# A change to a kernel

A Trainium2 kernel in raw Bass. Each change is traced through the code before it is run; then its result is given, and at the end why.

## The inputs

From the reference program:

~~~python
D_MODEL = 1024
BATCH = 1
SEQ = 256
DEPTH = 2
CTX_LEN = 256
GRID_W = 64
N_BRANCH = 4
BRANCH_W = D_MODEL // 2
RET_HEADS = 4
RET_DH = BRANCH_W // RET_HEADS
RET_CHUNK = 128
SC_KERNEL = 3
CF_KERNEL = 31
ATT_HEADS = 8
ATT_KV_HEADS = 2
ATT_DH = BRANCH_W // ATT_HEADS
ATT_KV_W = ATT_KV_HEADS * ATT_DH
ATT_BLOCK = 128
WINDOW = 128
ROPE_BASE = 10000.0
ROPE_AXIS_FREQS = ATT_DH // 4
EPS = 1e-6
NEG_INF = -1e30
IN_NAMES = ('ret_q', 'ret_k', 'ret_v', 'ret_z',
            'sc_b', 'sc_c', 'sc_x', 'sc_z',
            'cf_glu', 'cf_z',
            'att_q', 'att_k', 'att_v', 'att_z',
            'merge_gates')
IN_SIZES = (BRANCH_W, BRANCH_W, BRANCH_W, BRANCH_W,
            BRANCH_W, BRANCH_W, BRANCH_W, BRANCH_W,
            2 * BRANCH_W, BRANCH_W,
            BRANCH_W, ATT_KV_W, ATT_KV_W, BRANCH_W,
            N_BRANCH * D_MODEL)
IN_TOTAL = sum(IN_SIZES)
N_MIXERS = 2
N_A = (DEPTH + 1) // 2
N_B = DEPTH // 2
D_RNN = D_MODEL
RG_BLOCKS = 4
def setup_inputs(seed=0):
    out = dict(first_inputs(seed))
    for name, value in second_inputs(seed + 1).items():
        if name != "x":
            out[name + "_2"] = value
    return out
def setup_inputs(seed=0):
    import zlib
    import numpy as np
    out = dict(_drawn_inputs(seed))
    spreads = {}
    factors = {'cf_conv_b': 6.894,
     'cf_ln_b': 8.0,
     'att_sink': 8.0,
     'ffn_conv_b_2': 7.082,
     'rg_conv_b_2': 4.303,
     'rg_ba_2': 48.635,
     'rg_bx_2': 22.341,
     'gla_b_alpha_2': 8.0}
    for name, (base, spread) in spreads.items():
        noise = np.random.default_rng([zlib.crc32(name.encode()), seed]).standard_normal(out[name].shape)
        drawn = base * np.exp(spread * noise) if base else spread * noise
        out[name] = jnp.asarray(drawn.astype(out[name].dtype))
    for name, factor in factors.items():
        out[name] = (out[name] * factor).astype(out[name].dtype)
    return out
~~~

## The kernel

This version passes the check below. Parts that the changes do not touch are left out, as marked.

~~~python
from contextlib import ExitStack
import numpy as np
import concourse.bass as bass
from concourse import mybir
F32 = mybir.dt.float32
F32R = mybir.dt.float32r
ACT = mybir.ActivationFunctionType
ALU = mybir.AluOpType
AX_X = mybir.AxisListType.X
P = 128
D = 1024
KT = D // P
S = 256
ST = S // P
BW = 512
BT = BW // P
HEADS = 4
# ... lines 18 to 37 left out
LATE_N = S + 2
# ... lines 39 to 42 left out
IN_COL = dict(ret_q=0, ret_k=512, ret_v=1024, ret_z=1536, sc_b=2048, sc_c=2560, sc_x=3072, sc_z=3584,
              cf_a=4096, cf_g=4608, cf_z=5120, att_q=5632, att_kv=6144, att_z=6400, gates=6912)
BRANCHES = dict(ret=0, sc=1, cf=2, att=3)
MERGE_ORDER = ("sc", "ret", "att", "cf")
PARAMS = dict(norm_w=2 * 8, gn_w=2 * 4, sc_w=2 * 4 * SC_K, cf_w=2 * 4 * CF_K, cf_b=2 * 4, ln_w=2 * 4, ln_b=2 * 4,
# ... lines 48 to 50 left out
TABLES = dict(ident=P, ones=P, k_pos=4, eps=1, eps2=1, turn=P, band=2 * P, cos=S, sin=S, ahead=2 * S, behind=2 * S, q_pos=2 * S)
EARLY = 2 * P + 6
START = 4
MOD_SLOTS = 4
# ... lines 55 to 57 left out
def offsets(sizes):
    at, out = 0, {}
    for name, n in sizes.items():
        out[name] = (at, n)
        at += n
    return out, at
PARAM_AT, N_PARAM = offsets(PARAMS)
TABLE_AT, N_TABLE = offsets(TABLES)
# ... lines 66 to 78 left out
def program(nc, io, counts):
    ctx = ExitStack()
    with ctx:
# ... lines 82 to 85 left out
        counts = counts or dict(tensor=None, vector=None, scalar=None)
        tensor = Steps(sem("tensor_done"), counts["tensor"])
        vector = Steps(sem("vector_done"), counts["vector"])
# ... lines 89 to 100 left out
        mod_landed = [sem(f"mod_landed{i}") for i in range(MOD_SLOTS)]
# ... lines 102 to 111 left out
        g_hi, g_lo = (h[:, :, 0:LATE_N] for h in h_parts)
        in_hi, in_lo = (h_hi, h_hi), (h_lo, h_lo)
        w_parts = [sbuf(n, PARTS * KT * P, F32R)[:].rearrange("p (u t n) -> p u t n", u=PARTS, t=KT) for n in ("w_hi", "w_lo")]
        w_hi, w_lo = ([w[:, i] for i in range(PARTS)] for w in w_parts)
        def param(name, *dims):
            at, n = PARAM_AT[name]
            ap = params[:, at:at + n]
            if len(dims) == 1:
                return ap.rearrange("p (a b) -> p a b", a=dims[0])
            if len(dims) == 2:
                return ap.rearrange("p (a b c) -> p a b c", a=dims[0], b=dims[1])
            if len(dims) == 3:
                return ap.rearrange("p (a b c d) -> p a b c d", a=dims[0], b=dims[1], c=dims[2])
            return ap
        def table(name):
            at, n = TABLE_AT[name]
            return tables[:, at:at + n]
        ident, ones, turn = table("ident"), table("ones"), table("turn")
        ones_pp = ones
        eps = table("eps")
        shapes_at = TABLE_AT["cos"][0]
        shapes = tables[:, shapes_at:shapes_at + 2 * D]
        c_rows = shapes.rearrange("p (v n) -> p v n", v=2)
        at = TABLE_AT["ahead"][0]
        level = tables[:, at:at + LATE]
        gla_a = tables[0:16, at + LATE:at + LATE + 512]
        arena_cols = 18704
        with nc.sbuf_tensor("arena", [P, arena_cols], F32) as arena:
            pass
        arena_r = sbuf("arena_r", arena_cols, F32R)
        def carve(at, *dims):
            n = int(np.prod(dims))
            assert at + n <= arena_cols, (at, dims)
            ap = arena[:, at:at + n]
            if len(dims) == 2:
                return ap.rearrange("p (a b) -> p a b", a=dims[0])
            if len(dims) == 3:
                return ap.rearrange("p (a b c) -> p a b c", a=dims[0], b=dims[1])
            if len(dims) == 4:
                return ap.rearrange("p (a b c d) -> p a b c d", a=dims[0], b=dims[1], c=dims[2])
            return ap
        cx = carve(0, BT, 2, S + 2), carve(0, BT, 1, S + 2)
# ... lines 154 to 187 stand in the diff
            return att_o[:, n, S:2 * S]
# ... lines 189 to 195 stand in the diff
        yT = carve(0, KT, S)
        xb_pad = carve(4096, KT, S + RG_K - 1)
        xc, gel, rr, tt_, ix, a2 = (carve(6168 + 2048 * i, KT, S) for i in range(6))
        lv = carve(0, 8, GLA_H * S)
        gla_o = carve(4096, ST, D)
        gq, gk, la, le, gg = (carve(8192 + 1024 * i, GLA_H, S) for i in range(5))
        lprod, lsum = carve(10240, len(LEVELS), HALF), carve(10240 + LATE, HALF)
        r_sil = carve(11264, ST, D)
        gv = carve(13312, ST, D)
        attT = carve(15360, GLA_H, ST, S)
        gqf, gkf = carve(8192, GLA_H * S), carve(8192 + 1024, GLA_H * S)
        zT, scan_one = carve(17408, S), carve(17664, S)
        head_sums, head_dev, head_inv = (carve(17664 + 8 * i, 8) for i in range(3))
        ff_act = carve(4096, FT, S)
        ff_hi, ff_lo = (arena_r[:, c:c + (FT - 2 * KT) * S].rearrange("p (t s) -> p t s", s=S)
                        for c in (9728, 9728 + (FT - 2 * KT) * S))
        def ff_part(h, n):
            if n >= 2 * KT:
                return (ff_hi if h is h_hi else ff_lo)[:, n - 2 * KT, :]
            return h[:, n, S:2 * S] if n < KT else h[:, n - KT, 0:S]
# ... lines 216 to 220 left out
        c2_row = sbuf("c2_row", D)[:]
# ... lines 222 to 259 left out
        row_diag, fin_row = c2_row, carve(2048, D)
# ... lines 261 to 300 left out
        def section(l, name, i, run):
            tiles = (f"att_k {l}", f"att_v {l}") if name == "att_kv" else [f"{name} {l}.{2 * i + j}" for j in range(2)]
# ... lines 303 to 307 left out
                if w_units[v][2] != "rg late" or w_units[i][2] == "rg late":
                    u = v
            return u
        pairs = KT // 2 * len(MERGE_ORDER)
        mods = [("mod", 0, c) for c in range(16, 24)] + [("mod", 1, c) for c in range(24)]
        adas = [("ada", l, c) for l in range(2) for c in range(48)]
        def take_blocks(blocks, n):
            taken, blocks[:] = blocks[:n], blocks[n:]
            return taken
        mod_plan = {}
        for i, n in enumerate(IN_MODS):
            mod_plan[IN_STAGE, i] = take_blocks(adas, n)
        for pair in range(1, pairs):
            mod_plan[0, pair] = take_blocks(mods, 3 if pair < 4 else 2 if pair < pairs - 1 else 1) + \
                take_blocks(adas, 1 if pair < 4 else 3 if pair < pairs - 1 else 0)
        for n in range(KT // 2 - 1):
            mod_plan[0, pairs + n] = take_blocks(adas, 4)
        for pair in range(1, pairs):
            mod_plan[1, pair] = take_blocks(adas, 2 if pair >= KT // 2 else 0)
        assert not mods and not adas, (len(mods), len(adas))
# ... lines 328 to 334 stand in the diff
        for l in range(2):
            run = f"in {l}"
            for i in range(2):
                section(l, "sc_c", i, run)
                section(l, "sc_x", i, run)
            for i in range(2):
                section(l, "cf_g", i, run)
                section(l, "cf_a", i, run)
            for a in ("ret_q", "ret_k", "ret_v", "att_q"):
                for i in range(2):
                    section(l, a, i, run)
            section(l, "att_kv", 0, run)
            for n in ("sc_b", "sc_z"):
                for i in range(2):
                    section(l, n, i, run)
            run = f"merge {l}"
            def gate_slab(b, i):
                split_cols(f"w gate {l}.{b}.{i}", [f"gate {l}.{b}.{2 * i + j}" for j in range(2)], io["w_in"][l],
                           IN_COL["gates"] + D * BRANCHES[b] + 256 * i, run)
            for a in ("ret_z", "att_z"):
# ... lines 355 to 383 left out
        def rg_slab(nm, i):
            split_cols(f"w {nm} {i}", [f"{nm} {2 * i + j}" for j in range(2)], io["rg_w_in_2"][0],
                       256 * i + (D if nm == "rgx" else 0), "rg")
# ... lines 387 to 411 left out
        def side_tiles(l):
# ... lines 413 to 421 left out
            return names[:first], dict(zip(mid, names[first:])), in_step
        def start_slot(i):
            return carve(SLAB * i, KT, 256)
        def start_blocks(i):
            return carve(SLAB * i, 2, D)
# ... lines 427 to 434 left out
        def _(pe):
            state_ = dict(bank=0, layer=0)
# ... lines 437 to 461 left out
            def unit(name):
                u = unit_of[name]
                pe.wait_ge(*scalar.did(f"hi {u}"))
                pe.wait_ge(*vector.did(f"lo {u}"))
# ... lines 466 to 470 left out
            def three_products(out, ws, k, hi, lo, start, stop):
                pe.matmul(out, ws[0][:, k, :], hi, start=start, stop=False)
                pe.matmul(out, ws[0][:, k, :], lo, start=False, stop=False)
                return pe.matmul(out, ws[1][:, k, :], hi, start=False, stop=stop)
            def both_parts(name):
                def ready(k):
                    pe.wait_ge(*scalar.did(f"hi {name}.{k}"))
                    pe.wait_ge(*vector.did(f"lo {name}.{k}"))
                return ready
            def project(name, n, hi=tokens(in_hi), lo=tokens(in_lo), ready=None, tiles=KT):
                if ready:
                    w = unit(name)
                    out = open_bank(name)
                    for k in range(tiles):
                        ready(k)
                        m = three_products(out[:, 0:n], w, k, hi(k, n), lo(k, n), k == 0, k == tiles - 1)
                else:
# ... lines 488 to 493 left out
                    for k in range(tiles):
                        pe.matmul(out[:, 0:n], w[0][:, k, :], lo(k, n), start=False, stop=False)
                    pe.wait_ge(*vector.did(f"lo {u}"))
# ... lines 497 to 499 left out
            def project_group(names, n, ready, hi=tokens(in_hi), lo=tokens(in_lo), before=None, behind=0):
                opened = {}
                def products(name, k):
# ... lines 503 to 505 left out
                    m = three_products(out[:, 0:n], w, k, hi(k, n), lo(k, n), k == 0, k == KT - 1)
# ... lines 507 to 556 left out
            for l in range(2):
# ... lines 558 to 583 left out
                else:
# ... lines 585 to 589 left out
                    pe.wait_ge(*vector.did("shift lo n1 1"))
                    project_group(todo[:GROUP], LATE_N, both_parts("x1"), *late, before=last_sum)
                    for name in todo[GROUP:LATE_IN]:
                        project(name, LATE_N, *late)
                    for name in todo[LATE_IN:]:
                        project(name, S, ready=both_parts("n1 1") if name == todo[LATE_IN] else None)
                for n in range(BT):
                    project(f"ret_q {l}.{n}", nx)
                for n in range(BT):
                    project(f"ret_k {l}.{n}", 2 * S, ready=both_parts("n1 1 ctx") if l and n == 0 else None)
                for n in range(BT):
                    project(f"ret_v {l}.{n}", 2 * S)
                    if n:
                        turn_tokens(f"ret_v {l}.{n - 1}", act_t[(n - 1) % 2], 2 * ST)
                for n in range(BT):
                    project(f"att_q {l}.{n}", nx)
                    if n == 0:
                        turn_tokens(f"ret_v {l}.{BT - 1}", act_t[(BT - 1) % 2], 2 * ST)
                project(f"att_k {l}", 2 * S)
                project(f"att_v {l}", 2 * S)
                first, in_ret, in_step = side_tiles(l)
                for name in first:
                    project(name, nx)
                    if name == first[0]:
                        turn_tokens(f"att_v {l}", act_t[0], 2 * ST)
                for t in range(ST):
                    out = open_bank(f"kT {l}.{t}")
                    for hd in range(HEADS):
                        pe.wait_ge(*scalar.did(f"ret_k {l}.{hd}"))
                        m = pe.transpose(out[:, P * hd:P * hd + P], ret_k[:, hd, S + P * t:S + P * t + P], ident)
                    m.then_inc(*tensor.does(f"filled kT {l}.{t}"))
                for t in range(BT + 1):
                    src = att_q[:, t, 0:S] if t < BT else att_k[:, 0:S]
                    pe.wait_ge(*scalar.did(f"att_q {l}.{t}" if t < BT else f"att_k {l}"))
# ... lines 624 to 626 left out
                pe.wait_ge(*scalar.did(f"ret_v {l}.{BT - 1}"))
                for hd in range(HEADS):
                    out = open_bank(f"state {l}.{hd}")
                    for d in range(2):
                        pe.wait_ge(*vector.did(f"k_wt {l}.{ST - 1}.{d}"))
                        for t in range(ST):
                            m = pe.matmul(out[:, P * d:P * d + P], k_wt[d][:, t, hd, :],
                                          ret_v[:, ST + t, P * hd:P * hd + P], start=t == 0, stop=t == ST - 1)
                    m.then_inc(*tensor.does(f"filled state {l}.{hd}"))
                units = [(hd, g) for hd in range(HEADS) for g in groups]
                def ret_scores(hd, g):
                    name = f"rs {l}.{hd}.{g}"
                    pe.wait_ge(*scalar.did(f"ret_q {l}.{hd}"))
                    out = open_bank(name)
                    for j in range(ST):
                        m = pe.matmul(out[:, S * j:S * j + S], ret_k[:, hd, S * g + P * j:S * g + P * j + P],
                                      ret_q[:, hd, S * g:S * g + S], start=True, stop=True)
                    m.then_inc(*tensor.does("filled " + name))
                def ret_out(hd, g):
# ... lines 646 to 649 left out
                    if g == 0:
                        pe.wait_ge(*scalar.did(f"state {l}.{hd}"))
                        pe.wait_ge(*vector.did(f"q_wt {l}.{hd}"))
                    for t in range(ST):
                        rows = out[:, P * t:P * t + P]
                        for j in range(ST):
                            m = pe.matmul(rows, p_t[:, S * j + P * t:S * j + P * t + P],
                                          ret_v[:, ST * g + j, P * hd:P * hd + P], start=j == 0, stop=g == 1 and j == ST - 1)
                        for d in range(2 if g == 0 else 0):
                            m = pe.matmul(rows, dve_t[hd % 2][:, S * d + P * t:S * d + P * t + P], state[:, hd, d, :],
# ... lines 660 to 670 left out
                att = [(g, t, q) for g in groups for t in range(BT) for q in range(ST)]
                def att_scores(i):
                    g, t, q = att[i]
                    keys = 0 if g == 0 else S
                    for s in range(2):
                        name = f"as {l}.{i}.{s}"
                        rows = slice(64 * s, 64 * s + 64)
                        k_src = att_k if s == t // 2 else att_ks
                        out = open_bank(name)
                        pe.matmul(out[:, 0:2 * S - keys], att_q[rows, t, S * g + P * q:S * g + P * q + P],
                                  k_src[rows, keys:2 * S], start=True, stop=True)\
                            .then_inc(*tensor.does("filled " + name))
                def att_turn(i):
                    g, t, q = att[i]
                    for s in range(2):
                        name = f"at {l}.{i}.{s}"
# ... lines 687 to 691 left out
                def att_out(i):
                    g, t, q = att[i]
# ... lines 694 to 698 left out
                    for b in range(nb):
                        for s in range(2):
                            m = pe.matmul(out[64 * s:64 * s + 64, 0:P], att_v[:, 2 * g + b, c:c + 64],
                                          act_t[2 + s][:, P * b:P * b + P], start=b == 0, stop=b == nb - 1)
                    m.then_inc(*tensor.does("filled " + name))
                pe.wait_ge(*vector.did(f"att_q roped {l}.{BT - 1}"))
                pe.wait_ge(*vector.did(f"att_ks {l}"))
                pe.wait_ge(*scalar.did(f"att_v {l}"))
                att_scores(0)
                for i in range(len(att) + 2):
# ... lines 709 to 711 left out
                    if i + 1 < len(att):
# ... lines 713 to 717 left out
                    if 1 <= i <= len(att):
# ... lines 719 to 721 left out
                for t in range(BT):
                    pe.wait_ge(*vector.did(f"conv {l}.{t}"))
                    m = pe.matmul(out[:, 0:nx], ones_pp, f_br[:, t, 0:nx], start=t == 0, stop=t == BT - 1)
                m.then_inc(*tensor.does("filled " + name))
                def heads_turned():
                    for hd in range(HEADS):
                        pe.wait_ge(*vector.did(f"gr {l}.{hd}"))
                        out = open_bank(f"gt {l}.{hd}")
                        for t in range(nx // P):
                            m = pe.transpose(out[:, P * t:P * t + P], ret_o[:, hd, P * t:P * t + P], ident)
# ... lines 732 to 739 left out
                for b in MERGE_ORDER:
# ... lines 741 to 743 left out
                    for i in range(4):
# ... lines 745 to 748 left out
                        for j in range(2):
                            project(f"br {l}.{b}.{2 * i + j}", nx, part(branch_hi, 0), part(branch_lo[b], 0),
                                    None if i or j else both_parts(f"br {l}.{b}"), BT)
                keep_clock(3 if l == 0 else 5)
                for n in range(KT):
                    project(f"out {l}.{n}", nx, lambda k, n: merged_part(l, 0, k), lambda k, n: merged_part(l, 1, k),
                            None if n else both_parts(f"merged {l}"))
# ... lines 756 to 803 left out
            def rows_out(tag, chunks, part, ready, by_tile, between=None):
                if by_tile:
                    plain_chunks(tag)
                for c in range(PLAIN if by_tile else 0, 4):
                    outs = [open_bank(f"rows {tag}.{c}.{t}") for t in range(ST)]
                    for k0, k1, names in chunks(c):
                        units = [unit(name) for name in names]
                        slot = unit_of[names[0]] % PARTS
                        def products(k, t):
                            out = outs[t][:, 0:2 * P].rearrange("p (a n) -> p a n", a=2)
                            rows = slice(P * t, P * t + P)
                            hi, lo = (w[:, slot:slot + 2, k - k0, :] for w in w_parts)
                            pe.matmul(out, part(h_hi, k)[:, rows], hi, start=k == 0, stop=False)
                            pe.matmul(out, part(h_hi, k)[:, rows], lo, start=False, stop=False)
# ... lines 818 to 858 left out
            pe.wait_ge(*vector.did("shift lo n2 0"))
            project_group([f"rgx {n}" for n in range(GROUP)], LATE_N, both_parts("x2"), *late, before=last_sum)
            for n in range(GROUP, KT):
                project(f"rgx {n}", LATE_N, *late)
# ... lines 863 to 874 left out
            for n in range(KT):
                project(f"rgg {n}", LATE_N, *late)
# ... lines 877 to 887 left out
            pe.wait_ge(*vector.did("z lo"))
# ... lines 889 to 905 left out
            def project_rows(kind, i):
# ... lines 907 to 909 left out
                hi, lo = (w[:, slot:slot + 2] for w in w_parts)
# ... lines 911 to 918 left out
                for u in us:
                    pe.wait_ge(*vector.did(f"lo {u}"))
                for k in range(KT):
                    m = pe.matmul(out, in_hi[1][:, k, rows], lo[:, :, k, :], start=False, stop=k == KT - 1)
# ... lines 923 to 989 left out
        def _(sp):
            sp.dma_start(params[:], io["params"]).then_inc(params_landed, 16)
            sp.dma_start(tables[:, 0:EARLY], io["tables"][:, 0:EARLY]).then_inc(early_landed, 16)
            def start_scales(i):
                w = io["w_mod_t"][0][D + 256 * i:D + 256 * i + 256, :].rearrange("(j p) k -> p j k", p=P)
# ... lines 995 to 1003 left out
            def mod_blocks(l, pair, half):
                free = f"start mod {2 * START - 1}" if l == IN_STAGE else f"branch {l}.cf.{BT - 1}"
                blocks = mod_plan.get((l, pair), ())
                half_at = len(blocks) // 2
                for m in blocks if half is None else blocks[half_at:] if half else blocks[:half_at]:
                    n = mod_slot_of[m]
                    before = mod_order[n - MOD_SLOTS] if n >= MOD_SLOTS else None
# ... lines 1011 to 1020 left out
            for n, (name, src, _) in enumerate(stream):
                if name == "w rgo 0":
                    sp.wait_ge(*vector.did(f"expo 1.{HEADS - 1}"))
                    sp.wait_ge(*scalar.did(f"q_dec 1.{HEADS - 1}"))
# ... lines 1025 to 1040 left out
                if name == "w cf_z 0.0":
                    sp.wait_ge(*vector.did(f"expo 0.{HEADS - 1}"))
                    sp.wait_ge(*scalar.did(f"q_dec 0.{HEADS - 1}"))
                    sp.dma_start(shapes, io["c_rows"][:, 0:2 * D]).then_inc(c_rows_landed, 16)
# ... lines 1045 to 1054 left out
                due += [(n, IN_STAGE, i, None) for i, at in enumerate(IN_AT) if at == n]
# ... lines 1056 to 1066 left out
        def _(act):
# ... lines 1068 to 1075 left out
            fed = dict(n=0)
# ... lines 1077 to 1089 left out
            def late_parts(name, src, ready, gain, hi, k):
                act.wait_ge(*ready)
                nc.scalar.activation(hi[:, k, 2:LATE_N], src, ACT.Identity, scale=gain).then_inc(*scalar.does(f"hi {name}.{k}"))
# ... lines 1093 to 1100 left out
            def late_evacuate(name, dst, func=ACT.Identity, also=()):
                act.wait_ge(*vector.did("scaled " + name))
                out = bank(name)
                nc.scalar.activation(dst, out[:, 2:LATE_N], func, bias=late_bias(name))\
# ... lines 1105 to 1118 left out
            warmed = dict(n=0)
# ... lines 1120 to 1158 left out
            at = PARAM_AT["decay"][0]
            nc.scalar.activation(lp[0], params[:, at:at + 24], ACT.Abs).then_inc(*scalar.does("lp abs"))
# ... lines 1161 to 1166 left out
            for l in range(2):
                nx = 2 * S if l == 0 else S
                groups = (0, 1) if l == 0 else (0,)
                if l == 0:
# ... lines 1171 to 1173 left out
                    deviation("n1 0", 2 * S, D)
# ... lines 1175 to 1203 left out
                else:
# ... lines 1205 to 1218 left out
                    split_to(split_until("ret_q 1.0"))
                    normed_high("n1 1 ctx", 1, KT - 1)
                for n in range(BT):
                    projected(f"ret_q {l}.{n}", ret_q[:, n, 0:nx], also=[f"ret_q {l}.{n}"])
                for n in range(BT):
                    projected(f"ret_k {l}.{n}", ret_k[:, n, :], also=[f"ret_k {l}.{n}"], scale=K_SCALE)
                act.wait_ge(*vector.did(f"cx {l}.{BT - 1}"))
                def turned_v(n):
                    evacuate(f"turned ret_v {l}.{n}", ret_v[:, :, P * n:P * n + P], also=[f"ret_v {l}.{n}"])
                for n in range(BT):
                    projected(f"ret_v {l}.{n}", act_t[n % 2][:], also=[f"rows ret_v {l}.{n}"])
                    if n:
                        turned_v(n - 1)
                for n in range(BT):
                    projected(f"att_q {l}.{n}", att_q[:, n, 0:nx], also=[f"att_q {l}.{n}"])
                    if n == 0:
                        turned_v(BT - 1)
                projected(f"att_k {l}", att_k, also=[f"att_k {l}"])
                projected(f"att_v {l}", act_t[0][:], also=[f"rows att_v {l}"])
                split_to(split_until(f"sc_b {l}.0"))
                evacuate(f"turned att_v {l}", att_v, also=[f"att_v {l}"])
                first, in_ret, in_step = side_tiles(l)
                def side_out(name):
# ... lines 1242 to 1247 left out
                    if a in z_sil:
# ... lines 1249 to 1254 left out
                for hd in range(HEADS):
                    evacuate(f"state {l}.{hd}", state[:, hd, :, :], also=[f"state {l}.{hd}"])
                units = [(hd, g) for hd in range(HEADS) for g in groups]
                def ret_evacuate(hd, g):
                    evacuate(f"ro {l}.{hd}.{g}", ret_o[:, hd, S * g:S * g + S], also=[f"ret_o {l}.{hd}.{g}"])
# ... lines 1260 to 1276 left out
                att = [(g, t, q) for g in groups for t in range(BT) for q in range(ST)]
                def att_turned(i):
                    nb = 4 - 2 * att[i][0]
                    for s in range(2):
                        if i >= 1:
                            act.wait_ge(*tensor.did(f"filled ao {l}.{i - 1}"))
                        evacuate(f"at {l}.{i}.{s}", act_t[2 + s][:, 0:P * nb], also=[f"att_t {l}.{i}.{s}"])
                for i in range(len(att) + 1):
                    if i < len(att):
                        g, t, q = att[i]
# ... lines 1287 to 1303 left out
                def gates(a, ns):
                    for n in ns:
                        projected(f"{a}_z {l}.{n}", z_sil[a][:, n, 0:nx], ACT.Silu, [f"{a}_z {l}.{n}"])
                def high_parts(b):
                    for t in range(BT):
                        act.wait_ge(*vector.did(f"branch {l}.{b}.{t}"))
                        nc.scalar.activation(branch_hi[:, t, 0:nx], branch[b][:, t, 0:nx], ACT.Copy)\
                            .then_inc(*scalar.does(f"hi br {l}.{b}.{t}"))
                split_to(split_until(f"gate {l}.{MERGE_ORDER[0]}.{EARLY_GATES - 1}" if l else f"att_z {l}.{BT - 1}"))
                for n in range(BT):
                    act.wait_ge(*scalar.did(f"sc_z raw {l}.{n}"))
                    nc.scalar.activation(z_part(l, "sc", n), z_part(l, "sc", n), ACT.Silu)\
                        .then_inc(*scalar.does(f"sc_z {l}.{n}"))
                high_parts(MERGE_ORDER[0])
                for hd in range(HEADS):
                    act.wait_ge(*vector.did(f"gd {l}.{hd}"))
                    nc.scalar.activation(act_t[hd][:, 0:nx], ret_o[:, hd, 0:nx], ACT.Square)\
                        .then_inc(*scalar.does(f"sq gv {l}.{hd}"))
                gates("cf", range(2))
                act.wait_ge(*vector.did(f"gq {l}.{HEADS - 1}"))
                nc.scalar.activation(head_stats[2], head_stats[1], ACT.Sqrt, scale=1.0 / P, bias=eps)\
                    .then_inc(*scalar.does(f"dev gv {l}"))
                def heads_stored():
                    for hd in range(HEADS):
                        evacuate(f"gt {l}.{hd}", ret_o[:, hd, 0:nx], ACT.Identity, [f"gn {l}.{hd}"],
                                 scale=param("gn_w", 2)[:, l, hd:hd + 1])
                for k in range(BT):
                    act.wait_ge(*vector.did(f"gq {l}.{k}"))
                    act.wait_ge(*vector.did(f"ld {l}.{k}"))
                    nc.scalar.activation(act_t[k][:, 0:nx], f_br[:, k, 0:nx], ACT.Square)\
                        .then_inc(*scalar.does(f"sq lv {l}.{k}"))
                gates("cf", range(2, 3))
                if l == 0:
                    heads_stored()
                gates("cf", range(3, BT))
                deviation(f"lv {l}", nx, BW)
                if l:
                    heads_stored()
                def later_silus():
                    for a in ("ret", "att"):
                        for n in range(BT):
                            act.wait_ge(*scalar.did(f"{a}_z raw {l}.{n}"))
                            nc.scalar.activation(z_sil[a][:, n, 0:nx], z_sil[a][:, n, 0:nx], ACT.Silu)\
                                .then_inc(*scalar.does(f"{a}_z {l}.{n}"))
                    for n in range(BT):
                        act.wait_ge(*vector.did(f"ln {l}.{n}"))
                        nc.scalar.activation(f_br[:, n, 0:nx], f_br[:, n, 0:nx], ACT.Silu,
# ... lines 1351 to 1357 left out
                def merged_high(k):
                    act.wait_ge(*vector.did(f"merged {l}.{MERGE_ORDER[-1]}.{k}"))
                    nc.scalar.activation(merged_part(l, 0, k), merged_tile(l, k), ACT.Copy)\
                        .then_inc(*scalar.does(f"hi merged {l}.{k}"))
# ... lines 1362 to 1412 left out
                if l == 0:
                    split_to(split_until("sc_c 1.0"))
                    deviation("n1 1", 2 * S, D)
                else:
                    split_to(split_until("rgx 0"))
                    evacuate("n2 0", stat[:, 0:S], ACT.Sqrt, ["dev n2 0"], scale=1.0 / D, bias=table("eps2"))
# ... lines 1419 to 1431 left out
            def root(dst, src, ready, name):
                act.wait_ge(*ready)
                nc.scalar.activation(dst, src, ACT.Sqrt, scale=1.0 / D, bias=eps).then_inc(*scalar.does(name))
# ... lines 1435 to 1657 left out
        def _(dve):
# ... lines 1659 to 1671 left out
            def normed(name, groups, gain, shift, hi=h_hi, lo=h_lo):
                def tile(k):
                    if k >= 4:
                        after(f"lo {name}.{k - 4}")
# ... lines 1676 to 1680 left out
                def low(i):
                    dve.wait_ge(*scalar.did(f"hi {name}.{i}"))
                    after(f"normed {name}.{i}")
                    for g in groups:
                        sl = slice(S * g, S * g + S)
                        ins = nc.vector.scalar_tensor_tensor(lo[:, i, sl], dve_t[i % 4][:, sl], shift(i, g),
                                                             hi[:, i, sl].bitcast(F32), ALU.add, ALU.subtract)
                        step(ins, *([f"lo {name}.{i}"] if g == groups[-1] else []))
                return tile, low
            def late_low(name, src, gain, hi, lo, k):
                dve.wait_ge(*scalar.did(f"hi {name}.{k}"))
                step(nc.vector.scalar_tensor_tensor(lo[:, k, 2:LATE_N], src, gain, hi[:, k, 2:LATE_N].bitcast(F32),
                                                    ALU.mult, ALU.subtract), f"lo {name}.{k}")
            def shift_low(name, hi, lo, shift):
                dve.wait_ge(*scalar.did(f"shift hi {name}"))
                step(nc.vector.tensor_tensor(lo[:, :, 0:2], bcast(shift, 2), hi[:, :, 0:2].bitcast(F32), ALU.subtract),
                     f"shift lo {name}")
            def late_scale(name):
                filled(name)
                step(nc.vector.tensor_copy(late_bias(name), bank(name)[:, 0:1]))
                out = bank(name)[:, 2:LATE_N]
# ... lines 1702 to 1704 left out
            fed = dict(n=0)
            def split_to(last):
                while fed["n"] <= last:
# ... lines 1708 to 1714 left out
                    step(nc.vector.tensor_tensor(w_lo[u % PARTS][:, 0:nk, :], src,
                                                 w_hi[u % PARTS][:, 0:nk, :].bitcast(F32), ALU.subtract),
                         f"lo {u}", *(["used " + stream[n][0]] if half else []))
                    fed["n"] += 1
            def low_part(name, dst, src, hi):
                dve.wait_ge(*scalar.did("hi " + name))
                step(nc.vector.tensor_tensor(dst, src, hi.bitcast(F32), ALU.subtract), "lo " + name)
# ... lines 1722 to 1770 left out
            def decays():
                at = PARAM_AT["decay"][0]
                both = params[:, at:at + 24]
# ... lines 1774 to 1805 left out
            for l in range(2):
# ... lines 1807 to 1859 left out
                def short_in(n, late):
# ... lines 1861 to 1869 left out
                    if late:
                        ins = nc.vector.scalar_tensor_tensor(cx[l][:, n, 0, 1:S + 1], out[:, 2:LATE_N], late_bias(name),
# ... lines 1872 to 1886 left out
                def short_conv(k, n):
                    src, dst = cx[l][:, n, 0:ng, k:k + S], grouped(s_br[:, n, 0:nx])
                    if k == 0:
                        after(f"cx {l}.{n}")
                        step(nc.vector.tensor_scalar(dst, src, sw[:, l, k, n:n + 1], None, ALU.mult), f"sc {l}.{n}.{k}")
                    else:
                        after(f"sc {l}.{n}.{k - 1}")
                        step(nc.vector.scalar_tensor_tensor(dst, src, sw[:, l, k, n:n + 1], dst, ALU.mult, ALU.add),
                             f"sc {l}.{n}.{k}")
# ... lines 1896 to 1899 left out
                def normed_low(part, g, k):
                    sl = slice(S * g, S * g + S)
                    dve.wait_ge(*scalar.did(f"hi {part}.{k}"))
                    step(nc.vector.scalar_tensor_tensor(h_lo[:, k, sl], normed_at(g, k), mod1[1][:, k, g:g + 1],
                                                        h_hi[:, k, sl].bitcast(F32), ALU.add, ALU.subtract),
                         f"lo {part}.{k}")
# ... lines 1906 to 1925 left out
                else:
# ... lines 1927 to 1965 left out
                    split_for("ret_q 1.0")
# ... lines 1967 to 1971 left out
                for k in range(CF_K):
                    for n in range(BT):
                        if (BT * k + n) % 6 == 5:
                            split_to(min(fed["n"], unit_of[f"sc_z {l}.0"]))
                        src, dst = u_pad[l][:, n, 0:ng, k:k + S], grouped(f_br[:, n, 0:nx])
                        name = f"cf {l}.{n}.{k}" if k < CF_K - 1 else f"conv {l}.{n}"
# ... lines 1978 to 1981 left out
                        else:
                            after(f"cf {l}.{n}.{k - 1}")
# ... lines 1984 to 1987 left out
                def side_in(name):
                    if name.startswith("sc_b"):
                        n = int(name.split(".")[1])
                        filled(name)
                        step(nc.vector.tensor_tensor(s_br[:, n, 0:nx], bank(name)[:, 0:nx], s_br[:, n, 0:nx], ALU.mult),
# ... lines 1993 to 1998 left out
                for t in range(ST):
                    name = f"kT {l}.{t}"
                    filled(name)
                    for d in range(2):
                        step(nc.vector.tensor_tensor(k_wt[d][:, t, :, :], bank(name)[:].rearrange("p (h n) -> p h n", h=HEADS),
# ... lines 2004 to 2006 left out
                for t in range(BT + 1):
                    q = att_q[:, t, 0:S] if t < BT else att_k[:, 0:S]
# ... lines 2009 to 2016 left out
                    step(nc.vector.tensor_tensor(q, q, dve_t[t % 2][:, 0:S], ALU.add),
                         f"roped {l}.{t}", *([f"att_q roped {l}.{t}"] if t < BT else []))
                after(f"roped {l}.{BT}")
                step(nc.vector.tensor_copy(att_ks[0:64, :], att_k[64:P, :]))
                step(nc.vector.tensor_copy(att_ks[64:P, :], att_k[0:64, :]), f"att_ks {l}")
                units = [(hd, g) for hd in range(HEADS) for g in groups]
                for n, (hd, g) in enumerate(units):
                    if g == 0:
# ... lines 2025 to 2034 left out
                        dve.wait_ge(*scalar.did(f"ret_q {l}.{hd}"))
                        for d in range(2):
                            ins = nc.vector.tensor_tensor(dve_t[hd % 2][:, S * d:S * d + S], ret_q[:, hd, 0:S],
# ... lines 2038 to 2051 left out
                att = [(g, t, q) for g in groups for t in range(BT) for q in range(ST)]
                def att_max(i):
                    g, t, q = att[i]
# ... lines 2055 to 2075 left out
                def att_weights(i):
                    g, t, q = att[i]
# ... lines 2078 to 2087 left out
                    for s in range(2):
                        if i >= 2:
                            dve.wait_ge(*tensor.did(f"filled at {l}.{i - 2}.{s}"))
                        step(nc.vector.tensor_scalar(dve_t[2 * (i % 2) + s][:, 0:n], exps[o + s][:, 0:n],
                                                     soft_e[:, 4 + s:5 + s], None, ALU.mult), f"att_p {l}.{i}.{s}")
                def att_store(i):
                    g, t, q = att[i]
# ... lines 2095 to 2099 left out
                for i in range(len(att) + 3):
                    if i < len(att):
                        att_max(i)
                    if 1 <= i <= len(att):
# ... lines 2104 to 2114 left out
                for n in range(BT):
                    gate_branch("sc", n)
# ... lines 2117 to 2121 left out
                for hd in range(HEADS):
                    dve.wait_ge(*scalar.did(f"ret_o {l}.{hd}.{groups[-1]}"))
                    step(nc.vector.tensor_reduce(of_head(0, hd), by_tile(ret_o[:, hd, 0:nx]), AX_X, ALU.add), f"gm {l}.{hd}")
                for hd in range(HEADS):
                    after(f"gm {l}.{hd}")
                    step(nc.vector.scalar_tensor_tensor(by_tile(ret_o[:, hd, 0:nx]), bcast(of_head(0, hd), P), -1.0 / P,
                                                        by_tile(ret_o[:, hd, 0:nx]), ALU.mult, ALU.add), f"gd {l}.{hd}")
                name = f"lm {l}"
                filled(name)
                for t in range(BT):
                    step(nc.vector.scalar_tensor_tensor(f_br[:, t, 0:nx], bank(name)[:, 0:nx], -1.0 / BW,
                                                        f_br[:, t, 0:nx], ALU.mult, ALU.add),
# ... lines 2134 to 2136 left out
                def low_parts(b):
                    for t in range(BT):
                        low_part(f"br {l}.{b}.{t}", branch_lo[b][:, t, 0:nx], branch[b][:, t, 0:nx],
                                 branch_hi[:, t, 0:nx])
                low_parts(MERGE_ORDER[0])
                for hd in range(HEADS):
# ... lines 2143 to 2148 left out
                for hd in range(HEADS):
                    step(nc.vector.tensor_tensor(by_tile(ret_o[:, hd, 0:nx]), by_tile(ret_o[:, hd, 0:nx]),
# ... lines 2151 to 2154 left out
                for t in range(BT):
                    step(nc.vector.tensor_tensor(f_br[:, t, 0:nx], f_br[:, t, 0:nx], stat2[:, 0:nx], ALU.mult),
                         f"ln {l}.{t}")
                def later_branch(a):
                    for n in range(BT):
                        if a == "ret":
                            dve.wait_ge(*scalar.did(f"gn {l}.{n}"))
                        if a == "cf":
                            dve.wait_ge(*scalar.did(f"ln {l}.{n}"))
                        gate_branch(a, n)
                if l == 0:
                    later_branch("ret")
                    later_branch("att")
                    split_for(f"gate {l}.{MERGE_ORDER[0]}.0")
                    later_branch("cf")
                def merged_low(k):
                    low_part(f"merged {l}.{k}", merged_part(l, 1, k), merged_tile(l, k), merged_part(l, 0, k))
# ... lines 2172 to 2175 left out
                for b in MERGE_ORDER:
                    ahead = bool(l) and b == MERGE_ORDER[0]
                    for n in range(KT):
# ... lines 2179 to 2190 left out
                        if b == MERGE_ORDER[0]:
                            step(nc.vector.tensor_tensor(merged_tile(l, n), bank(name)[:, 0:nx], gate_at(l, m),
                                                         ALU.mult), f"gated {l}.{m}", f"merged {l}.{b}.{n}", "emptied " + name)
                        else:
# ... lines 2195 to 2199 left out
                            after(f"merged {l}.{MERGE_ORDER[MERGE_ORDER.index(b) - 1]}.{n}")
                            step(nc.vector.tensor_tensor(merged_tile(l, n), merged_tile(l, n), dve_t[m % 4][:, 0:nx],
                                                         ALU.add), f"merged {l}.{b}.{n}", f"added {l}.{m}")
# ... lines 2203 to 2322 left out
            def ffn(l):
# ... lines 2324 to 2326 left out
                for i in range(11):
# ... lines 2328 to 2355 left out
                    if l == 0 and i == KT + 1:
                        dve.wait_ge(*scalar.did("z hi"))
                        step(nc.vector.tensor_tensor(z_lo, param("gla_z", KT), z_hi.bitcast(F32), ALU.subtract), "z lo")
# ... lines 2359 to 2563 left out
    return dict(tensor=tensor.now, vector=vector.now, scalar=scalar.now)
# ... lines 2565 to 2639 left out
~~~

## The check

Each version is built for the chip and then run in the instruction-level simulator with its race detector on. The run must end, and the outputs must be finite and agree with the reference within bounds. A version can fail by a data race, a semaphore race, a deadlock, NaN or inf, wrong values, a read of memory that it has not written, or a refusal by the build. The simulator fills memory that was never written with NaN and refuses most reads of bytes that still belong to an earlier tile.

## Change 1, to the kernel above

~~~diff
--- before.py
+++ after.py
@@ -154,34 +154,34 @@
         u_pad = carve(0, BT, 2, S + 2 * PAD), carve(BT * (S + 2), BT, 1, S + 2 * PAD)
         k_wt = [carve(1024 * i, ST, HEADS, P) for i in range(2)]
         att_o = carve(0, BT, 2 * S)
-        s_br = carve(2288, BT, 2 * S)
-        f_br = carve(4336, BT, 2 * S)
-        ret_q = ret_o = carve(6384, BT, 2 * S)
-        ret_k, ret_v = carve(8432, BT, 2 * S), carve(10480, 2 * ST, BW)
-        att_q = carve(12528, BT, 2 * S)
-        z_sil = dict(ret=carve(8432, BT, 2 * S), att=carve(10480, BT, 2 * S), cf=carve(12528, BT, 2 * S))
-        merged = carve(8432, KT, 2 * S)
-        att_k, att_ks = carve(14576, 2 * S), carve(15088, 2 * S)
-        att_v = carve(15600, 2 * ST, P)
-        state = carve(16112, HEADS, 2, P)
+        s_br = carve(2304, BT, 2 * S)
+        f_br = carve(4352, BT, 2 * S)
+        ret_q = ret_o = carve(6400, BT, 2 * S)
+        ret_k, ret_v = carve(8448, BT, 2 * S), carve(10496, 2 * ST, BW)
+        att_q = carve(12544, BT, 2 * S)
+        z_sil = dict(ret=carve(8448, BT, 2 * S), att=carve(10496, BT, 2 * S), cf=carve(12544, BT, 2 * S))
+        merged = carve(8448, KT, 2 * S)
+        att_k, att_ks = carve(14592, 2 * S), carve(15104, 2 * S)
+        att_v = carve(15616, 2 * ST, P)
+        state = carve(16128, HEADS, 2, P)
         branch = dict(ret=ret_o, sc=s_br, cf=f_br, att=att_o)
         def merged_part(l, lo, k):
             if l:
                 at = (0, 6400)[k // 4] + 2 * S * (k % 4) + S * lo
                 return arena_r[:, at:at + S]
             if k < 6:
-                at = (0, 2288, 6384)[k // 2] + 4 * S * (k % 2) + 2 * S * lo
+                at = (0, 2304, 6400)[k // 2] + 4 * S * (k % 2) + 2 * S * lo
                 return arena_r[:, at:at + 2 * S]
             return (h_lo if lo else h_hi)[:, k, :]
         def parts_of(at):
             return arena_r[:, at:at + BT * 2 * S].rearrange("p (t s) -> p t s", t=BT)
-        branch_hi = parts_of(16656)
-        z_sil["sc"] = carve(16656, BT, 2 * S)
+        branch_hi = parts_of(16640)
+        z_sil["sc"] = carve(16640, BT, 2 * S)
         def z_part(l, a, n):
             if l == 0:
                 return z_sil[a][:, n, :]
             return f_br[:, n, S:2 * S] if a == "sc" else z_sil[a][:, n, 0:S]
-        branch_lo = dict(ret=parts_of(6384), sc=parts_of(2288), cf=parts_of(4336), att=parts_of(0))
+        branch_lo = dict(ret=parts_of(6400), sc=parts_of(2304), cf=parts_of(4352), att=parts_of(0))
         def merged_tile(l, n):
             return merged[:, n, S:2 * S] if l else merged[:, n, :]
         def early_gate(n):
@@ -189,7 +189,7 @@
         def gate_at(l, m):
             return early_gate(m) if l and m < EARLY_GATES else act_t[m % 4][:, 0:2 * S if l == 0 else S]
         x1_hi, x1_lo = (arena_r[:, c:c + KT * LATE_N].rearrange("p (t s) -> p t s", t=KT)
-                        for c in (8432, 8432 + KT * LATE_N))
+                        for c in (8448, 4336))
         def row_of(i):
             return arena[:, 17408 + 2 * P * i:17408 + 2 * P * i + 2 * P]
         start_scratch = carve(16384, D)
@@ -328,7 +328,7 @@
         mod_order = [m for blocks in mod_plan.values() for m in blocks]
         mod_slot_of = {m: i for i, m in enumerate(mod_order)}
         def mod_slot(m):
-            return carve(12560 + D * (mod_slot_of[m] % MOD_SLOTS), D)
+            return carve(12544 + D * (mod_slot_of[m] % MOD_SLOTS), D)
         def mod_in(m):
             n = mod_slot_of[m]
             return mod_landed[n % MOD_SLOTS], 16 * (n // MOD_SLOTS + 1)
~~~

### Trace

1. Hunks in order.
- Hunk 1: `s_br`, `f_br`, `ret_q`/`ret_o`, `ret_k`, `ret_v`, `att_q`, the three `z_sil` entries, `merged`, `att_k`, `att_ks`, `att_v` and `state` move up 16 columns. `merged_part` at l = 0 uses bases (0, 2304, 6400). `branch_hi` and `z_sil["sc"]` move down from 16656 to 16640. `branch_lo` follows its branches.
- Hunk 2: `x1_hi` moves from 8432 to 8448. `x1_lo` moves from 10496 to 4336.
- Hunk 3: the mod slots start at 12544 instead of 12560.
No semaphore, PSUM bank or shape changes.

2. Sizes with BT = 4, S = 256, KT = 8, LATE_N = 258. A `BT, 2 * S` buffer takes 2048 columns. The new map is:
- `u_pad[0]` 0..2288 (4·2·286)
- `s_br` 2304..4352, `f_br` 4352..6400
- `ret_q` 6400..8448, `ret_k` 8448..10496, `ret_v` 10496..12544
- `att_q` 12544..14592, `att_k` 14592..15104, `att_ks` 15104..15616
- `att_v` 15616..16128, `state` 16128..17152
- `branch_hi` 16640..18688, inside the 18704 of `arena_cols`
The main buffers stay adjacent and disjoint, and `u_pad[0]` ends 16 columns below `s_br`.

3. Does `state` meet new users at its end? It shared 16656..17136 with `z_sil["sc"]` before, and shares 16640..17152 now. Head 2 starts at 16128 + 512 = 16640, so the shared heads are 2 and 3. Formerly head 2 was 16624..16880 and head 3 16880..17136, so the pair was the same. `z_sil["sc"]` tile 0 is 16640..17152, the tile that formerly covered both heads. No new pair of buffers arises, and the same waits cover it.

4. Mod slots: 12544..13568, ..14592, ..15616, ..16640. `merged` is 8448 + 4096 = 12544, so it ends where slot 0 starts. The last slot ends at `branch_hi`. During merging the load waits for `branch {l}.cf.3`, after which `z_sil["cf"]` (12544..14592) has been read. In the input stage slot 0 and slot 1 cover `att_q`, slot 2 covers exactly `att_k` and `att_ks`, and slot 3 covers `att_v` and the start of `state`. Formerly `att_k` touched slots 1 and 2 and `att_v` touched 2 and 3, so the set of pairs shrinks. `ret_v` ends at 12544 and meets no slot. `start_scratch` 16384..17408 meets slot 3 as before.

5. `merged_part` at l = 1 keeps 0..2048 and 6400..8448. The second range is now exactly `ret_o`, formerly `ret_o` without its first 16 columns plus the first 16 columns of `merged` tile 0. `merged_tile(1, 0)` is `merged[:, 0, S:2 * S]`, at 8704..8960. No overlap.

6. `merged_part` at l = 0, k = 0..5: hi at base + 1024·(k % 2), lo 512 later. k = 0 and 1 take 0..2048, k = 2 and 3 take 2304..4352, k = 4 and 5 take 6400..8448, and k = 6 and 7 go to `h_hi`/`h_lo`. In particular k = 3 lo is 2304 + 1024 + 512 = 3840..4352.

7. The x1 buffers hold 8·258 = 2064 columns each. `x1_hi` is 8448..10512. `x1_lo` is 4336..6400, which is all of `f_br` plus 4336..4352, the last 16 columns of `s_br`. Formerly both lay in 8432..12560, over `merged` and away from every l = 0 `merged_part`. What lives in 4336..4352 when `x1_lo` is first written?

8. At l = 0 the tail of `s_br` belongs to three values. `branch_lo["sc"]`, split from the branch sc, is read by `br 0.sc.*`, the first branch in `MERGE_ORDER`, so both are finished early. The third is `merged_part(0, 1, 3)`, read by `project(f"out {l}.{n}", nx, ...)` for n in 0..7 with nx = 512. `three_products` streams `lo(3, 512)` = 3840..4352 for every n, so these 16 columns are live until out 0.7 has passed k = 3.

9. When is `x1_lo` tile 0 written? `late_low` writes `lo[:, k, 2:LATE_N]`, for k = 0 columns 4338..4594. Its only printed wait is `scalar.did(f"hi {name}.{k}")`. That step comes from `late_parts`, which does `act.wait_ge(*ready)` and then writes `hi[:, k, 2:LATE_N]`, one tile at a time. The reader is equally per tile: `project_group(todo[:GROUP], LATE_N, both_parts("x1"), ...)` waits for `hi x1.k` and `lo x1.k` one k at a time. The normalisation is applied afterwards, by `late_scale`. The parts therefore need neither the statistics nor the other tiles.

10. First tile: out 0.0 fills, the residual of tile 0 is formed, ScalarE writes x1 hi 0 and then VectorE writes 4338..4594. Meanwhile TensorE may be on a later out, whose k = 3 product reads 3840..4352. The common columns are 4338..4352, tokens 498..511 of merged tile 3 lo. The completion of out 0.0 says nothing about a later out. The engines are independent and ordered only by semaphores, as the Trainium skill's architecture overview states. A wait for all of out 0 before x1 tile 0 would close this. The calls passing `ready` are left out, so that wait cannot be excluded.

11. Does the printed structure favour either case? x1 has its own storage, while the analogous x2 uses `g_hi, g_lo`, slices of h. At l = 0 h holds merged parts 6 and 7, which the outs read to the end. Separate storage is what a stream written between the outs needs. Another reason could be that n1 1 is written into h while x1 is still read. That weakens the inference without removing it. Under the old placement streaming was harmless, because `merged` itself is dead once `merged_high` and `merged_low` have copied it, which `both_parts("merged 0")` requires before the outs.

12. The middle trip: x1 lo 1 is 4594..4852, wholly in `f_br`. `branch_lo["cf"]` at 4352..6400 is read by `br 0.cf.*`, issued before the outs. Matmuls complete in program order by the Trainium skill's TensorE page, so a filled out 0.0 covers them. Last trip: x1 lo 7 is 6142..6400, just below `merged_part(0, 0, 4)` at 6400. Only the 16-column spill meets the live parts.

13. Layer 1: the conv writes `f_br[:, n, 0:256]`, tile 0 at 4352..4608, over `x1_lo` tiles 0 and 1. Late projections `todo[:LATE_IN]` read those. The conv needs `u_pad[1]`, fed by cf_a, whose place against `LATE_IN` is left out. If cf_a comes after the late ones, in-order matmuls close it. `s_br` at l = 1 reaches only 3840..4096, clear of 4336. `z_part(1, "sc", n)` in `f_br` is filled by later projections.

14. `x1_hi` reaches 10512, 16 columns into `ret_v`. ret_v 1 is stored after projections issued behind the late ones, so TensorE order covers it.

15. Weighing: the shifts and mod slots close by arithmetic. The leading fault is `x1_lo` tile 0 (4338..4352) against `merged_part(0, 1, 3)` (3840..4352), written per tile while later out products may still read it. The written values would be finite, so a detector would report the unordered pair before any comparison of outputs. The forecast is a data race, with doubt left by the omitted `ready` of x1.

Verdict before the run: it fails with a data race (chance of passing: 27 in 100).

### Result

The version failed with a data race.

~~~text
RaceCondition: Single-core race (core 0)
WRITE(arena_r) without proper synchronization with prior op READ(arena_r) which is PE instruction #2908, but this WRITE is only synchronized with PE instructions through #2869.
Prior Instruction I-3649 :  PE Matmult out=[dt.float32@bank4_set:[[512, 128], [1, 512]]] in=[dt.float32r@arena_r_set+3840:[[18704, 128], [1, 512]], dt.float32r@w_hi_set+3456:[[4096, 128], [1, 128]]] start_tensor_calc=False stop_tensor_calc=False tile_size=(128, 128) tile_position=(0, 0) 
Current Instruction I-19076 : DVE TensorTensor wait:S[scalar_done]>=391 out=[dt.float32r@arena_r_set+4336:[[18704, 128], [258, 8], [1, 2]]] in=[dt.float32@mods_set+48:[[340, 128], [2, 8], [0, 2]], dt.float32@arena_r_set+8448:[[18704, 128], [258, 8], [1, 2]]] op=AluOpType.subtract  update:S[vector_done]++1
~~~

## Trying a fix

Steps 8 and 10 found the pair: PE #2908 reads `merged_part(0, 1, 3)`, 3840..4352, in an out product; `x1_lo` starts at 4336. The printed writer is `shift_low`'s `[258, 8], [1, 2]`, ahead of step 9's `late_low`. Basing sc storage at 2288 frees 4336..4352.

~~~diff
--- before.py
+++ after.py
@@ -155,5 +155,5 @@
         k_wt = [carve(1024 * i, ST, HEADS, P) for i in range(2)]
         att_o = carve(0, BT, 2 * S)
-        s_br = carve(2304, BT, 2 * S)
+        s_br = carve(2288, BT, 2 * S)
         f_br = carve(4352, BT, 2 * S)
         ret_q = ret_o = carve(6400, BT, 2 * S)
@@ -171,5 +171,5 @@
                 return arena_r[:, at:at + S]
             if k < 6:
-                at = (0, 2304, 6400)[k // 2] + 4 * S * (k % 2) + 2 * S * lo
+                at = (0, 2288, 6400)[k // 2] + 4 * S * (k % 2) + 2 * S * lo
                 return arena_r[:, at:at + 2 * S]
             return (h_lo if lo else h_hi)[:, k, :]
@@ -182,5 +182,5 @@
                 return z_sil[a][:, n, :]
             return f_br[:, n, S:2 * S] if a == "sc" else z_sil[a][:, n, 0:S]
-        branch_lo = dict(ret=parts_of(6400), sc=parts_of(2304), cf=parts_of(4352), att=parts_of(0))
+        branch_lo = dict(ret=parts_of(6400), sc=parts_of(2288), cf=parts_of(4352), att=parts_of(0))
         def merged_tile(l, n):
             return merged[:, n, S:2 * S] if l else merged[:, n, :]
~~~

`u_pad[0]` ends at 2288, sc storage and merged parts 2 and 3 then fill 2288..4336, and `x1_lo` fills 4336..6400, below part 4. The br 0.cf reads precede the outs and are likely covered by the wait through #2869. The remaining risk is layer 1, where the conv rewrites `f_br` over `x1_lo`; the cf_a fills likely follow all late reads. No count changes, so a pass is favoured. Chance of passing: 86 in 100.

The patched version passed the check.

The patched version passed, with sc storage and l = 0 merged parts 2 and 3 ending at 4336, where `x1_lo` starts. It was not run on a chip. The patch cures the overlap and adds no order. It gives up the 16-column move of those buffers, and so the gap above `u_pad[0]`. That `shift_low` runs "ahead of" `late_low` is a guess at left-out lines. What the wait through #2869 covers and where the cf_a fills stand also rest on lines that are not printed. The three edits were tested only together.

## Why change 1 failed

A buffer may cover columns that TensorE still reads only if each write to those columns is ordered after the last of those reads. This follows from the engines being ordered by semaphores alone. Before the change no such wait was needed: `x1_lo` lay at 10496..12560, over the end of `merged` and 32 columns past it, clear of every l = 0 `merged_part`.

The result on a chip could be wrong. The Trainium skill's architecture page calls unsynced concurrent access to the same memory a real hazard; an early write would feed shift residuals into the products of tokens 496 and 497. No chip run shows it.

The trace in hindsight. The forecast was right, but the reported writer was missed. The new columns in step 7 and the live columns in step 8 decided it.

Step 8 is false in saying that `three_products` streams the part "for every n". `ready` is `None` for n > 0, so those outs take the `else` branch, whose `pe.matmul(out[:, 0:n], w[0][:, k, :], lo(k, n), start=False, stop=False)` reads the same columns. Step 7 puts the old x1 buffers "over `merged`", but `merged` ended at 12528 and `x1_lo` at 12560.

Step 9 is false in answering "When is `x1_lo` tile 0 written?" with `late_low` alone. The printed `shift_low` also writes it, at `lo[:, :, 0:2]`, columns 4336 and 4337. Step 15's "(4338..4352)" therefore excludes the two columns reported. Step 10's race through `late_low` would be a second pair, which no run reported; the patched version lacks that overlap.

Steps 9 to 11 guessed at left-out calls and at streaming between the outs. The first result settles that no wait orders `shift_low` after all the out reads of `merged_part(0, 1, 3)`. It does not settle when `late_low` runs. Step 13 left open the order of cf_a against `LATE_IN`. The patched version keeps `x1_lo` over `f_br` and passed, so the check found no unordered pair there.

To carry over. When a buffer is moved over another's tail, list every writer of it, small column-slice writes such as `[:, :, 0:2]` included, and check that each is ordered after the last read or write of what lay in the columns it writes.
